# A change to a kernel

A Trainium2 kernel in raw Bass. Each change is traced through the code before it is run; then its result is given, and at the end why.

## The inputs

From the reference program:

~~~python
D_MODEL = 2048
BATCH = 1
SEQ = 256
DEPTH = 1
CTX_LEN = 256
GRID_W = 64
MIX_WIDTH = D_MODEL
HYENA_WIDTH = MIX_WIDTH // 2
HYENA_GROUPS = 8
HYENA_PROJ = 3 * HYENA_WIDTH
FILTER_BANDS = 16
FILTER_EMB = 1 + 2 * FILTER_BANDS
FILTER_HIDDEN = 64
FILTER_TARGET = 1e-2
FILTER_FAST_PCT = 0.3
FILTER_SLOW_PCT = 1.5
GLA_HEADS = 8
GLA_DV = (MIX_WIDTH - HYENA_WIDTH) // GLA_HEADS
GLA_DK = GLA_DV // 2
GLA_QK = GLA_HEADS * GLA_DK
GLA_V = GLA_HEADS * GLA_DV
GLA_RANK = 16
GLA_GATE_TAU = 16.0
GLA_CHUNK = 64
GLA_STATE_COLS = GLA_QK + GLA_V + 2 * GLA_RANK
GLA_PROJ = GLA_STATE_COLS + GLA_QK + GLA_V
IN_WIDTH = HYENA_PROJ + GLA_PROJ
D_FF = 5632
NORM_EPS = 1e-6
kernel_name = 'hybrid_hyena_gla_dit_block'
_drawn_inputs = setup_inputs
def setup_inputs(seed: int = 0) -> dict:
    key = jax.random.key(seed)
    ks = jax.random.split(key, 28)
    def nrm(k, shape, scale):
        return jax.random.normal(k, shape, jnp.float32) * scale
    d = D_MODEL
    return {
        'x': nrm(ks[0], (BATCH, SEQ, d), 1.0),
        'c': nrm(ks[1], (BATCH, d), 1.0),
        'ctx': nrm(ks[2], (BATCH, CTX_LEN, d), 1.0),
        'c_ctx': nrm(ks[3], (d,), 1.0),
        'w_mod': nrm(ks[4], (DEPTH, d, 6 * d), 0.5 * d ** -0.5),
        'b_mod': nrm(ks[5], (DEPTH, 6 * d), 0.02),
        'g_attn': 1.0 + nrm(ks[6], (DEPTH, d), 0.02),
        'w_in': nrm(ks[7], (DEPTH, d, IN_WIDTH), d ** -0.5),
        'hy_conv': nrm(ks[8], (DEPTH, 3, HYENA_PROJ), 3 ** -0.5),
        'hy_w1': nrm(ks[9], (DEPTH, FILTER_EMB, FILTER_HIDDEN), FILTER_EMB ** -0.5),
        'hy_b1': nrm(ks[10], (DEPTH, FILTER_HIDDEN), 0.1),
        'hy_freq': 1.0 + nrm(ks[11], (DEPTH, FILTER_HIDDEN), 0.02),
        'hy_w2': nrm(ks[12], (DEPTH, FILTER_HIDDEN, FILTER_HIDDEN), FILTER_HIDDEN ** -0.5),
        'hy_b2': nrm(ks[13], (DEPTH, FILTER_HIDDEN), 0.1),
        'hy_w3': nrm(ks[14], (DEPTH, FILTER_HIDDEN, 2 * HYENA_WIDTH), FILTER_HIDDEN ** -0.5),
        'hy_bias': nrm(ks[15], (DEPTH, HYENA_WIDTH), 0.5),
        'hy_out_g': 1.0 + nrm(ks[16], (DEPTH, HYENA_WIDTH), 0.02),
        'gla_wg_f': nrm(ks[17], (DEPTH, GLA_RANK, GLA_QK), GLA_RANK ** -0.5),
        'gla_bg_f': nrm(ks[18], (DEPTH, GLA_QK), 0.1),
        'gla_wg_b': nrm(ks[19], (DEPTH, GLA_RANK, GLA_QK), GLA_RANK ** -0.5),
        'gla_bg_b': nrm(ks[20], (DEPTH, GLA_QK), 0.1),
        'gla_out_g': 1.0 + nrm(ks[21], (DEPTH, GLA_DV), 0.02),
        'w_out': nrm(ks[22], (DEPTH, MIX_WIDTH, d), MIX_WIDTH ** -0.5),
        'g_ffn': 1.0 + nrm(ks[23], (DEPTH, d), 0.02),
        'ffn_w_up': nrm(ks[24], (DEPTH, d, 2 * D_FF), d ** -0.5),
        'ffn_conv': nrm(ks[25], (DEPTH, 3, 3, D_FF), 9 ** -0.5),
        'ffn_w_down': nrm(ks[26], (DEPTH, D_FF, d), D_FF ** -0.5),
        'g_final': 1.0 + nrm(ks[27], (d,), 0.02),
    }
def setup_inputs(seed=0):
    import zlib
    import numpy as np
    out = dict(_drawn_inputs(seed))
    spreads = {}
    factors = {'c_ctx': 3.357,
     'g_attn': 5.981,
     'hy_freq': 8.0,
     'hy_out_g': 8.0,
     'gla_wg_f': 3.255,
     'gla_bg_f': 8.0,
     'gla_wg_b': 2.834,
     'gla_bg_b': 8.0,
     'gla_out_g': 8.0,
     'g_ffn': 8.0,
     'g_final': 2.827}
    for name, (base, spread) in spreads.items():
        noise = np.random.default_rng([zlib.crc32(name.encode()), seed]).standard_normal(out[name].shape)
        drawn = base * np.exp(spread * noise) if base else spread * noise
        out[name] = jnp.asarray(drawn.astype(out[name].dtype))
    for name, factor in factors.items():
        out[name] = (out[name] * factor).astype(out[name].dtype)
    return out
~~~

## The kernel

This version passes the check below. Parts that the changes do not touch are left out, as marked.

~~~python
from contextlib import ExitStack
import numpy as np
import concourse.bass as bass
from concourse import mybir
ALU = mybir.AluOpType
ACT = mybir.ActivationFunctionType
AXX = mybir.AxisListType.X
F32 = mybir.dt.float32
F32R = mybir.dt.float32r
I32 = mybir.dt.int32
P = 128
D = 2048
T = 256
KT = D // P
HYW = 1024
HEADS, DK, DV, CH = 8, 64, 128, 64
RANK = 16
FF = 5632
FT = FF // P
# ... lines 20 to 24 left out
C_GV = C_K + HEADS * DK
C_R = C_GV + HEADS * DV
C_Q = C_R + 2 * RANK
C_G = C_Q + HEADS * DK
# ... lines 29 to 34 left out
G_R, G_Q, G_KV, G_G = 12, 13, 15, 18
# ... lines 36 to 40 left out
def quad_of(G):
    if G < G_KV:
        return QB + G
    if G < G_G:
        return QB + G_KV + 2 * (G - G_KV)
    return QB + G_KV + 6 + (G - G_G)
QC = quad_of(NGRP - 1) + 1
# ... lines 48 to 50 left out
NUP = FT // 2
NGATE = KT
V_C, V_CC, V_GA, V_GF, V_HB, V_HG, V_GG, V_FR, V_B1, V_B2 = 0, 16, 32, 48, 64, 72, 80, 81, 82, 83
V_BM, V_HC, V_FC = 84, 180, 252
# ... lines 55 to 74 left out
class Own:
    def __init__(self, eng, sem, base=0):
        self.eng, self.sem, self.n, self.base = eng, sem, 0, base
# ... lines 78 to 81 left out
    def wait(self, back=0):
        self.eng.wait_ge(self.sem, self.base + self.n - back)
def build(nc, a, out):
    with ExitStack() as ctx:
# ... lines 86 to 104 left out
        rs = at("rs", 131.875, [P, 4])
# ... lines 106 to 110 left out
        xtok = at("xtok", 48, [P, 2, D])
        ctok = at("ctok", 64, [P, 2, D])
# ... lines 113 to 121 left out
        junk = at("junk", 138, [P, D])
# ... lines 123 to 151 left out
        qt = at("qt", 170, [P, 4, T])
# ... lines 153 to 168 left out
        xm = at("xm", 138, [P, 2, D])
        gab = at("gab", 154, [P, D])
# ... lines 171 to 180 left out
        graw = at("graw", 16, [P, D])
        gacc = at("gacc", 40, [P, D])
        gsc = at("gsc", 132.1875, [P, 1])
        ssj = at("ssj", 48, [P, 512])
        gfb = at("gfb", 64, [P, D])
        gfin = at("gfin", 72, [P, D])
        dr = at("dr", 198, [P, 2, 2, 512])
        ft_ = at("ft_", 124, [P, 2, 512])
        ps = ctx.enter_context(nc.psum_tensor("ps", [P, 8, 512], F32))
        names = """conds ident_in packed packed1 packed2 consts_in sel_in mask_in x_in0 x_in1 ctx_in0 ctx_in1 fload w3_in decay_in fwd_in tables raw0 raw1 raw2 raw3 raw4 raw5 hi_ready lo_dve lo_pool pe_done
# ... lines 191 to 194 left out
            gx_ready hx_f32 hx_pool hx_hi_ready hx_ready hc_hi_ready hc_ready  mid_tap hy_evac z_done zt_ps zt_sb dft_ps cplx y_ps y2_done
            y3_done hsq_done hms_ps hln gln hrt_done hy_f32 hy_hi hy_mix  q_evac kv_act kv_dve g_evac red_ps red_sb
            wg_zero wg_in rT_ready rT_one la_ps la_exp la_done cum_ps exps pairs_in kdc u_ps sc_set states o_ps gsq_done gms_ps grt_done g_f32 g_prod g_hi g_mix scm_zero
            x_again ga_bias ga_ps ga_ready  wo_evac xm_done ssm rstd2 dg2 xt_ps h2_f32 h2_hi h2_ready
            ap_zero  a_evac conv_done silu_done act_f32 act_h act_ready
            gfin_in gf_bias gf_ps gf_ready  dn_evac dn_sum ssf rstd3 rinv rsum dn_mul xg epsok fin0 fin1 out_done""".split()
        S = {n: ctx.enter_context(nc.semaphore(n)) for n in names}
# ... lines 202 to 205 left out
        def piece(w, k0, kn, c0, cn):
            cols = slice(c0, c0 + cn) if isinstance(c0, int) else bass.ds(c0, cn)
# ... lines 208 to 220 left out
        def load_sub(sp, q, l, src, kn, cn):
            r, _ = place(q, l)
            if not isinstance(q, int):
                sp.wait_ge(S["pe_done"], q * 4 + l - 3)
            elif earlier(4 * q + l):
                sp.wait_ge(S["pe_done"], earlier(4 * q + l)[-1] + 1)
            sp.dma_start(raw[:, r, 0:kn * cn].rearrange("p (t c) -> p t c", t=kn), src).then_inc(RAW[r], 16)
        def round_sub(act, q, l, n=1024):
            r, count = place(q, l)
            act.wait_ge(RAW[r], count * 16)
            act.activation(hi[:, r, 0:n], raw[:, r, 0:n], ACT.Copy).then_inc(S["hi_ready"], 1)
        def rest_sub(eng, q, l, n=1024):
            r, _ = place(q, l)
            eng.wait_ge(S["hi_ready"], (q + l // 4) * 4 + l % 4 + 1)
            eng.tensor_tensor(lo[:, r, 0:n], raw[:, r, 0:n], hi[:, r, 0:n].bitcast(F32), ALU.subtract)\
                .then_inc(S["lo_dve" if l % 4 < 3 else "lo_pool"], 1)
        JOBS = [(quad_of(G), s, 128 if G == G_R else 1024) for G in range(NGRP) for s in range(subs_of(G))]
# ... lines 238 to 243 left out
        def rest_ahead(eng, n, pool=False):
            if n + LEAD < len(JOBS):
                q, l, size = JOBS[n + LEAD]
                if (l % 4 == 3) == pool:
                    rest_sub(eng, q, l, size)
# ... lines 249 to 256 left out
        def mod_chunk(m):
            return (3 * D, 3 * D + 1024, 4 * D, 4 * D + 1024, 2 * D, 2 * D + 1024, 5 * D, 5 * D + 1024)[m // 16]
# ... lines 259 to 267 left out
        def sub_src(G, s):
# ... lines 269 to 273 left out
            if G < G_KV:
                return piece(w_in, 4 * s, 4, C_Q + 256 * (G - G_Q), 256), 4, 256
# ... lines 276 to 279 left out
        def _(sp):
# ... lines 281 to 335 left out
            for G in range(NGRP):
                for s in range(subs_of(G)):
                    src, kn, cn = sub_src(G, s)
                    load_sub(sp, quad_of(G), s, src, kn, cn)
# ... lines 340 to 345 left out
                    if (G, s) == (G_Q + 1, 3):
                        sp.wait_ge(S["wg_zero"], 1)
                        for d, (w, b) in enumerate((("gla_wg_f", "gla_bg_f"), ("gla_wg_b", "gla_bg_b"))):
                            sp.dma_start(wg[RANK * d:RANK * d + RANK, d, :], a[w][0]).then_inc(S["wg_in"], 16)
                            sp.dma_start(wg[2 * RANK:NB, d, :], a[b]).then_inc(S["wg_in"], 16)
            for l in range(32):
                load_sub(sp, QC, l, piece(w_out, 2 * (l % 8), 2, 512 * (l // 8), 512), 2, 512)
                mod_loads(NB_SUBS + l - AFTER)
                if l == 5:
                    sp.wait_ge(S["o_ps"], 4)
                    sp.dma_start(xm[:, :, :], a["x"][0].rearrange("(t p) c -> p t c", p=P)).then_inc(S["x_again"], 16)
                    sp.dma_start(gab[:, :], b_mod[2 * D:3 * D].partition_broadcast(P)).then_inc(S["ga_bias"], 16)
            def up_loads(i, gate=False):
                for s in range(8):
                    if s == 3 and gate:
                        sp.wait_ge(S["gate_used"], i)
                        sp.dma_start(graw[:, :], w_mod[bass.ds(i * P - P, P), 5 * D:6 * D]).then_inc(S["gate_in"], 16)
                    load_sub(sp, QD + i * 2, s, piece(w_up, 4 * (s % 4), 4, i * 256 + FF * (s // 4), 256), 4, 256)
            up_loads(0)
            with sp.Fori(1, NGATE + 1) as i:
                up_loads(i, gate=True)
            with sp.Fori(NGATE + 1, NUP) as i:
                up_loads(i)
            for l in range(88):
                g, s = divmod(l, 22)
                load_sub(sp, QE, l, piece(w_down, 2 * s, 2, 512 * g, 512), 2, 512)
                if l == 1:
                    sp.wait_ge(S["pe_done"], 4 * QE)
# ... lines 374 to 380 stand in the diff
        def _(pe):
            def ch_sub(q, s, banks, x_hi, x_lo, operand=False, width=256):
                nt = max(1, width // P)
                m = min(P, width)
                r, _ = place(q, s)
                if operand:
                    pe.wait_ge(S["hx_ready"], 2 * (s + 1))
                    pe.wait_ge(S["hx_pool"], 2 * (s + 1))
                hi_in(pe, q, s)
                h = hi[:, r, 0:4 * width].rearrange("p (t c) -> p t c", t=4)
                l = lo[:, r, 0:4 * width].rearrange("p (t c) -> p t c", t=4)
                for k in range(4):
                    for j in range(nt):
                        w = h[:, k, j * P:j * P + m]
                        o = ps[0:m, banks[j], 0:T]
                        pe.matmul(o, w, x_hi[:, 4 * s + k, :], start=(s == 0 and k == 0), stop=False)
                        pe.matmul(o, w, x_lo[:, 4 * s + k, :], start=False, stop=False)
                lo_in(pe, q, s)
                for k in range(4):
                    for j in range(nt):
                        mm = pe.matmul(ps[0:m, banks[j], 0:T], l[:, k, j * P:j * P + m], x_hi[:, 4 * s + k, :],
                                       start=False, stop=(s == 3 and k == 3))
                mm.then_inc(S["pe_done"], 1)
            def tok_sub(q, l, s, last, tiles):
# ... lines 405 to 416 left out
                mm.then_inc(S["pe_done"], 1)
# ... lines 418 to 480 left out
            for g in range(8):
                for s in range(8):
# ... lines 483 to 498 left out
                    mm.then_inc(S["pe_done"], 1)
# ... lines 500 to 538 left out
            def dft_back(h):
                pe.wait_ge(S["cplx"], h + 1)
# ... lines 541 to 567 left out
            def pair_sums(p):
                cs = slice(P * p, P * p + P)
# ... lines 570 to 577 left out
                for d, tri in enumerate((K_TF, K_TB)):
                    for t in range(2):
                        pe.matmul(ps[:, 4, 256 * d + P * t:256 * d + P * t + P], la[:, d, t, cs], con[:, tri, :],
                                  start=True, stop=True)
                for d, tri in enumerate((K_SF, K_SB)):
                    for t in range(2):
                        pe.matmul(ps[:, 5, 256 * d + P * t:256 * d + P * t + P], con[:, tri, :], la[:, d, t, cs],
                                  start=True, stop=True)
                pe.matmul(ps[:, 6, 0:P], con[:, K_SC, :], la[:, 0, 2, cs], start=True, stop=False)
                pe.matmul(ps[:, 6, 0:P], con[:, K_AL, :], la[:, 0, 3, cs], start=False, stop=True)
                pe.matmul(ps[:, 6, P:2 * P], con[:, K_SC, :], la[:, 0, 3, cs], start=True, stop=True)
                pe.matmul(ps[:, 6, 2 * P:3 * P], con[:, K_PC, :], la[:, 1, 2, cs], start=True, stop=True)
                pe.matmul(ps[:, 6, 3 * P:4 * P], con[:, K_PC, :], la[:, 1, 3, cs], start=True, stop=False)
                pe.matmul(ps[:, 6, 3 * P:4 * P], con[:, K_AL, :], la[:, 1, 2, cs], start=False, stop=True)
                for t in range(2):
                    mm = pe.transpose(ps[:, 7, P * t:P * t + P], ktok[:, t, cs], ident())
                mm.then_inc(S["cum_ps"], 1)
            def pair_products(p):
# ... lines 596 to 614 left out
                for hh in range(2):
                    b = 7 if hh == 0 else 4
                    rr = slice(64 * hh, 64 * hh + 64)
# ... lines 618 to 622 left out
            def pair_out(p):
                pe.wait_ge(S["sc_set"], 8 * (p + 1))
                pe.wait_ge(S["states"], 8 * (p + 1))
                for hh in range(2):
                    rr = slice(64 * hh, 64 * hh + 64)
                    hcol = slice(DV * (2 * p + hh), DV * (2 * p + hh) + DV)
# ... lines 629 to 650 left out
            for G in range(NGRP):
                q = quad_of(G)
                pair = (2 * (G % 2), 2 * (G % 2) + 1)
                for s in range(subs_of(G)):
                    if s == 0:
# ... lines 656 to 661 left out
                        elif G == G_Q:
                            pe.wait_ge(S["hy_evac"], 24)
                        elif G == G_Q + 1:
                            pe.wait_ge(S["rT_ready"], 2)
                        elif G < G_G:
                            if G == G_KV:
                                pe.wait_ge(S["q_evac"], 2)
# ... lines 669 to 678 left out
                    if G == G_R:
# ... lines 680 to 696 left out
                        mm.then_inc(S["pe_done"], 1)
# ... lines 698 to 704 left out
                    for h, at5, at3, ay, am in ((0, (5, 0), (5, 3), (6, 3), (8, 0)), (1, (11, 0), (11, 3), (G_R, 3), (G_Q + 1, 0))):
# ... lines 706 to 756 left out
            for j in range(8):
                if j >= 4:
                    pe.wait_ge(S["h2_f32"], 2 * (j - 3))
                for i in range(2):
                    for t in range(2):
                        k = 2 * j + i
                        mm = pe.matmul(ps[:, 4 + j % 4, 256 * i + P * t:256 * i + P * t + P], xm[:, t, P * k:P * k + P],
# ... lines 764 to 766 left out
            def up_body(i, first):
                for s in range(8):
# ... lines 769 to 779 left out
                    l = lo[:, r, :].rearrange("p (t c) -> p t c", t=4)
                    for k in range(4):
                        for j in range(2):
                            o = ps[:, 2 * g + j, 0:T]
                            pe.matmul(o, h[:, k, j * P:j * P + P], hx_hi[:, 4 * r + k, :], start=(r == 0 and k == 0), stop=False)
                            pe.matmul(o, h[:, k, j * P:j * P + P], hx_lo[:, 4 * r + k, :], start=False, stop=False)
                    lo_in(pe, q, s)
                    for k in range(4):
                        for j in range(2):
                            mm = pe.matmul(ps[:, 2 * g + j, 0:T], l[:, k, j * P:j * P + P], hx_hi[:, 4 * r + k, :],
                                           start=False, stop=(r == 3 and k == 3))
                    mm.then_inc(S["pe_done"], 1)
            up_body(0, True)
            with pe.Fori(1, NGATE + 1) as i:
                up_body(i, False)
            pe.wait_ge(S["gate_used"], NGATE + 1)
            for c in range(4):
                mm = pe.matmul(ps[:, 4 + c, :], con[:, K_ONE, :], gacc[:, 512 * c:512 * c + 512], start=True, stop=True)
            mm.then_inc(S["gf_ps"], 1)
            with pe.Fori(NGATE + 1, NUP) as i:
                up_body(i, False)
            def act_of(x, t):
                return lambda k: x[:, k, P * t:P * t + P]
            for g in range(4):
                for s in range(22):
# ... lines 805 to 817 stand in the diff
        @block.scalar
        def _(act):
            def f(o, i, fn, sem, **kw):
                act.activation(o, i, fn, **kw).then_inc(S[sem], 1)
            act.wait_ge(S["cond_sb"], 1)
            f(sc[:, :, :], vec[:, 0:32].rearrange("p (a b) -> p a b", a=2), ACT.Silu, "sc_done")
            act.wait_ge(S["sc_done"], 1)
            act.wait_ge(S["cv_zero"], 1)
            for j in range(2):
                f(cvec[:, :, 2 * j], sc[:, j, :], ACT.Copy, "cv_hi")
            def turn_evac(t):
                act.wait_ge(S["xn_ps"], t + 1)
                f(xn[:, t, :], ps[:, 4 + t % 4, 0:T], ACT.Copy, "xn_act")
                f(cn[:, t, :], ps[:, 4 + t % 4, T:2 * T], ACT.Copy, "xn_act")
            def square_in(j):
                act.wait_ge(S[("x_in0", "x_in1", "ctx_in0", "ctx_in1")[j]], 16)
                if j:
                    act.wait_ge(S["sq_done"], j)
                act.activation(junk[:, :], (xtok, ctok)[j // 2][:, j % 2, :], ACT.Square, accum_out=ss[:, j:j + 1])\
                    .then_inc(S["sq_done"], 1)
            for l in range(64):
                round_sub(act, QA, l)
                if l == 6:
                    act.wait_ge(S["f1_arg"], 1)
                    f(h1[:, :], sr[:, :], ACT.Sin, "f1_sb")
# ... lines 843 to 847 left out
                if l == 38:
                    act.wait_ge(S["sq_done"], 4)
                    act.wait_ge(S["epsok"], 1)
                    f(rs[:, 0:4], ss[:, 0:4], ACT.Sqrt, "rstd_done", scale=1.0 / D, bias=eps[:, 0:1])
                n, odd = divmod(l - LAG - L_SPEC, 2)
                if odd and 0 <= n < 8:
                    part, j = divmod(n, 4)
                    act.wait_ge(S["kf_ps"], n + 1)
                    f((kre, kim)[part][:, j // 2, 512 * (j % 2):512 * (j % 2) + 512], ps[:, 4 + j, :], ACT.Copy, "kf_sb")
                c = l - LAG - L_NYQ
                if 0 <= c < 2:
                    act.wait_ge(S["kf_ps"], 9 + c)
                    act.wait_ge(S["kf_sb"], 8)
                    f(kim[0:1, 0, 512 * c:512 * c + 512], ps[0:1, 4 + c, :], ACT.Copy, "kf_sb")
# ... lines 862 to 864 left out
            def operand_hi(t, src, dst, j, sem):
                f(dst[:, t, :], src[:, t, :], ACT.Identity, sem, scale=gx[:, j, t:t + 1], bias=mcol[:, j, t:t + 1])
            def hy_mid(G):
# ... lines 868 to 880 left out
                act.wait_ge(S["pe_done"], 4 * (quad_of(G) + 1))
                for jj in range(2):
                    tile = col // P + 4 * half + 2 * jg + jj
                    f(dst[:, 2 * jg + jj, :], ps[:, 2 * (G % 2) + jj, 0:T], ACT.Copy, "mid_tap",
                      scale=vec[:, V_HC + 24 + tile:V_HC + 25 + tile])
            def hyena(h, step):
                if step == 0:
                    for t in range(2):
# ... lines 889 to 891 left out
                        f(zt[:, t, :], ps[:, 4 + t, :], ACT.Copy, "zt_sb")
# ... lines 893 to 895 left out
                if step == 2:
# ... lines 897 to 899 left out
                    f(rt[:, :, :], rt[:, :, :], ACT.Exp, "hrt_done", scale=-0.5)
                if step == 3:
                    act.wait_ge(S["hy_f32"], 4 * (h + 1))
                    f(hm_hi[:, 4 * h:4 * h + 4, :], bv[:, :, :], ACT.Copy, "hy_hi")
            def kv_evac(G):
                act.wait_ge(S["pe_done"], 4 * quad_of(G) + 8)
                if G == G_KV:
                    act.wait_ge(S["cplx"], 2)
                else:
                    act.wait_ge(S["hy_mix"], 2)
                for b in range(2):
                    dst = ktok[:, b, :] if G == G_KV else vtok[:, b, 512 * (G - G_KV - 1):512 * (G - G_KV)]
                    ins = act.activation(dst, ps[:, b, :], ACT.Copy)
                ins.then_inc(S["kv_act"], 1)
            def softplus(j):
# ... lines 915 to 919 left out
                f(ea[:, :], ea[:, :], ACT.Exp, "act_own", scale=-1.0)
                act.wait_ge(S["act_own"], 2 * j + 2)
                f(ea[:, :], ea[:, :], ACT.Ln, "la_exp", bias=1.0)
            def gla(slot):
                p, k = divmod(slot, 5)
                if k == 0 and p < 4:
# ... lines 926 to 928 left out
                    f(ke[:, :, :].rearrange(flat), ps[:, 4, :], ACT.Exp, "exps", scale=-1.0)
# ... lines 930 to 934 left out
                if k == 4 and p < 4:
# ... lines 936 to 938 left out
                    f(grt[:, :, :], grt[:, :, :], ACT.Exp, "grt_done", scale=-0.5)
                if slot % 4 == 2 and slot >= 6 and (slot - 6) // 4 < 4:
                    g = (slot - 6) // 4
                    act.wait_ge(S["pe_done"], 4 * (quad_of(G_G + g) + 1))
                    if g == 3:
                        act.wait_ge(S["g_mix"], 1)
                    z = (2 * g + 2) % 8
                    f(sg[:, z:z + 2, :], ps[:, 2 * (g % 2):2 * (g % 2) + 2, 0:T], ACT.Silu, "g_evac")
                if slot - 1 in PROD:
                    p = PROD[slot - 1]
                    act.wait_ge(S["g_prod"], p + 1)
                    f(gm_hi[:, 2 * p:2 * p + 2, :], sg[:, 2 * p:2 * p + 2, :], ACT.Copy, "g_hi")
            HYS = {(5, 2): (0, 0), (7, 3): (0, 1), (8, 1): (0, 2), (8, 3): (0, 3),
                   (11, 2): (1, 0), (G_Q + 1, 0): (1, 1), (G_Q + 1, 1): (1, 2), (G_Q + 1, 3): (1, 3)}
            for n in range(-LEAD, 0):
                round_ahead(act, n)
            act.wait_ge(S["vt_sb"], 3)
            act.wait_ge(S["gx_ready"], 4)
            act.wait_ge(S["xn_dve"], KT)
            act.wait_ge(S["xn_act"], KT)
            for G in range(NGRP):
                for s in range(subs_of(G)):
                    if G == 0:
                        for t in range(4 * s, 4 * s + 4):
                            operand_hi(t, xn, hx_hi, 0, "hx_hi_ready")
                    round_ahead(act, place_of[G, s])
                    if 1 <= G < 5:
                        operand_hi(4 * G - 4 + s, cn, hc_hi, 1, "hc_hi_ready")
                    if 1 <= G <= G_R and s == 2:
# ... lines 968 to 973 stand in the diff
                        softplus(s)
                    if (G, s) == (G_KV + 2, 0):
                        softplus(7)
                    if (G, s) == (G_KV + 2, 7):
                        gla(0)
                    if G >= G_G and (G, s) != (G_G, 0):
                        gla(4 * (G - G_G) + s)
            def ssq(g):
                for t in range(2):
                    act.wait_ge(S["xm_done"], 2 * g + t + 1)
                    if g + t:
                        act.wait_ge(S["ssm"], 2 * g + t)
                    act.activation(sqj[:, :], xm[:, t, 512 * g:512 * g + 512], ACT.Square,
                                   accum_out=ss[:, 4 * t + g:4 * t + g + 1]).then_inc(S["ssm"], 1)
            for g in range(4):
                for s in range(8):
                    round_ahead(act, NB_SUBS + 8 * g + s)
                    if g == 0:
                        gla(16 + s)
                    if g >= 1 and s == 3:
                        ssq(g - 1)
            for n in range(NB_SUBS + 32, len(JOBS) - LEAD):
                round_ahead(act, n)
            ssq(3)
            act.wait_ge(S["rsum"], 1)
            f(rs[:, 0:2], rs[:, 0:2], ACT.Sqrt, "rstd2", scale=1.0 / D, bias=eps[:, 0:1])
            for j in range(8):
                act.wait_ge(S["h2_f32"], 2 * j + 2)
                f(hx_hi[:, 2 * j:2 * j + 2, :], h2f[:, j % 2, :, :], ACT.Copy, "h2_hi")
# ... lines 1003 to 1005 left out
            def act_hi_of(i):
                act.wait_ge(S["act_f32"], i + 1)
                f(act_hi[:, bass.ds(i * 2, 2), :], a32[:, :, :], ACT.Copy, "act_h")
            def up_body(i, first):
                q = QD + i * 2
                for s in range(4 if first else 0, 8):
                    if s == 7:
                        act.wait_ge(S["pe_done"], q * 4 + 4)
                        if not first:
                            act.wait_ge(S["conv_done"], i)
                        for j in range(2):
                            f(ap[:, j, :, 1:65], ps[:, j, 0:T].rearrange("p (y x) -> p y x", y=4), ACT.Copy, "a_evac")
# ... lines 1018 to 1024 left out
            with act.Fori(1, NUP) as i:
                up_body(i, False)
            silu_of(NUP - 1)
            act_hi_of(NUP - 1)
            def ssq_e(g):
                for t in range(2):
                    act.wait_ge(S["dn_sum"], 2 * g + t + 1)
                    if g + t:
                        act.wait_ge(S["ssf"], 2 * g + t)
                    act.activation(ssj[:, :], xm[:, t, 512 * g:512 * g + 512], ACT.Square,
                                   accum_out=ss3[:, 4 * t + g:4 * t + g + 1]).then_inc(S["ssf"], 1)
            for l in range(88):
                if l == 0:
                    act.wait_ge(S["gf_ps"], 1)
                round_sub(act, QE, l)
                if l in (24, 46):
                    g = l // 22 - 1
                    act.wait_ge(S["pe_done"], 4 * QE + 22 * (g + 1))
                    if g == 0:
                        act.wait_ge(S["act_ready"], NUP)
                    for t in range(2):
                        f(dr[:, g, t, :], ps[:, 2 * g + t, :], ACT.Copy, "dn_evac")
                if l in (48, 54, 72):
                    ssq_e({48: 0, 54: 1, 72: 2}[l])
            ssq_e(3)
# ... lines 1050 to 1056 stand in the diff
            def sg_(ins, sem):
                ins.then_inc(S[sem], 1)
            def mod_unit(m):
                c, k = divmod(m, 16)
                src = mraw[:, m % 2, :]
                dst = acc[:, c % 2, :]
                dve.wait_ge(MOD[m % 2], 16 * (m // 2 + 1))
                if k == 0:
                    if 2 <= c < 6:
                        dve.wait_ge(S["red_ps"], c - 1)
                    sg_(dve.tensor_scalar(dst, src, sc[:, 0, k:k + 1], None, ALU.mult), "mod_used")
                else:
                    dve.wait_ge(S["mod_used"], m)
                    sg_(dve.scalar_tensor_tensor(dst, src, sc[:, 0, k:k + 1], dst, ALU.mult, ALU.add), "mod_used")
            sg_(dve.memset(eps[:, :], EPS), "epsok")
            dve.wait_ge(S["vt_ps"], 1)
            sg_(dve.tensor_copy(vec[:, 0:32], ps[:, 3, 0:32]), "cond_sb")
            dve.wait_ge(S["cv_hi"], 2)
            for j in range(2):
                sg_(dve.tensor_tensor(cvec[:, :, 2 * j + 1], sc[:, j, :], cvec[:, :, 2 * j].bitcast(F32), ALU.subtract),
                    "cv_ready")
            def sine_arg(src, b, sem):
                own(dve.tensor_scalar(sa[:, :], src, vec[0:HID, b:b + 1], vec[0:HID, V_FR:V_FR + 1], ALU.add, ALU.mult))
                own.wait()
                own(dve.tensor_scalar(sk[:, :], sa[:, :], 1.0 / (2 * np.pi), 12582912.0, ALU.mult, ALU.add))
# ... lines 1082 to 1084 left out
                own(dve.scalar_tensor_tensor(sr[:, :], sk[:, :], -6.28125, sa[:, :], ALU.mult, ALU.add))
                own.wait()
                own(dve.scalar_tensor_tensor(sr[:, :], sk[:, :], 6.28125 - 2 * np.pi, sr[:, :], ALU.mult, ALU.add))
# ... lines 1088 to 1093 left out
            def rows_out(g):
                dve.wait_ge(S["pe_done"], 8 * (g + 1))
# ... lines 1096 to 1098 left out
            def tap(j):
# ... lines 1100 to 1103 left out
                sg_(dve.tensor_tensor(taps[:, t, 512 * c:512 * c + 512], ps[:, 4 + j % 4, :],
                                      decay[:, t, 512 * (c % 2):512 * (c % 2) + 512], ALU.mult), "h3_sb")
            for l in range(64):
# ... lines 1107 to 1135 left out
                if l == 40:
                    dve.wait_ge(S["rstd_done"], 1)
                    own(dve.reciprocal(rs[:, 0:4], rs[:, 0:4]))
                    own.wait()
                    for j in range(4):
                        sg_(dve.tensor_scalar(diag[:, j, :], ident(), rs[:, j:j + 1], None, ALU.mult), "diag_ready")
# ... lines 1142 to 1151 left out
            for j in range(2):
                sg_(dve.scalar_tensor_tensor(gx[:, j, :], mcol[:, j, 16:32], 1.0, vec[:, V_GA:V_GA + 16], ALU.add, ALU.mult),
# ... lines 1154 to 1158 left out
            def operand_lo(t, src, dst, dst_hi, j, hi_sem, sem):
# ... lines 1160 to 1164 left out
                ins = dve.tensor_scalar(hf[:, b, :], src[:, t, :], gx[:, j, t:t + 1], mcol[:, j, t:t + 1], ALU.mult, ALU.add)
# ... lines 1166 to 1172 left out
            def hy_sides(G):
# ... lines 1174 to 1179 left out
                for jj in range(2):
                    o, src = dst[:, 2 * jg + jj, :], ps[:, 2 * (G % 2) + jj, :]
                    w = V_HC + col // P + 4 * half + 2 * jg + jj
                    own(dve.scalar_tensor_tensor(o[:, 1:T], src[:, 0:T - 1], vec[:, w:w + 1], o[:, 1:T], ALU.mult, ALU.add))
                for jj in range(2):
# ... lines 1185 to 1187 left out
                    sg_(dve.scalar_tensor_tensor(o[:, 0:T - 1], src[:, 1:T], vec[:, w:w + 1], o[:, 0:T - 1], ALU.mult, ALU.add),
                        "hy_evac")
            def spectra_product(h):
                cs = slice(512 * h, 512 * h + 512)
                dve.wait_ge(S["dft_ps"], h + 1)
                t0, t1 = tt[:, 0, :], tt[:, 1, :]
                for f in range(2):
                    re, im = ps[:, 4 + f, :], ps[:, 6 + f, :]
                    own(dve.tensor_tensor(t0, re, kre[:, f, cs], ALU.mult))
                    own(dve.tensor_tensor(t1, im, kim[:, f, cs], ALU.mult))
                    own(dve.tensor_tensor(yf[:, 2 + f, :], re, kim[:, f, cs], ALU.mult))
# ... lines 1199 to 1204 left out
                    own(dve.tensor_tensor(t0, im, kre[:, f, cs], ALU.mult))
# ... lines 1206 to 1211 left out
                    else:
                        sg_(dve.tensor_tensor(yf[:, 3, :], yf[:, 3, :], t0, ALU.add), "cplx")
            def hyena(h, step):
                if step == 0:
                    spectra_product(h)
                if step == 1:
                    dve.wait_ge(S["y_ps"], h + 1)
                    for j in range(4):
                        sg_(dve.scalar_tensor_tensor(bv[:, j, :], bv[:, j, :], vec[:, V_HB + 4 * h + j:V_HB + 4 * h + j + 1],
                                                     ps[:, 4 + j // 2, T * (j % 2):T * (j % 2) + T], ALU.mult, ALU.add), "y2_done")
                if step == 2:
                    dve.wait_ge(S["hrt_done"], h + 1)
                    for j in range(4):
                        sg_(dve.scalar_tensor_tensor(bv[:, j, :], bv[:, j, :], vec[:, V_HG + 4 * h + j:V_HG + 4 * h + j + 1],
                                                     rt[:, j, :], ALU.mult, ALU.mult), "hy_f32")
            def kv_evac(G):
                dve.wait_ge(S["pe_done"], 4 * quad_of(G) + 8)
# ... lines 1229 to 1242 left out
            def pair_in(p):
                dve.wait_ge(S["exps"], 4 * p + 4)
                for d in range(2):
                    sg_(dve.tensor_tensor(qe[:, d, :], qt[:, p, :], ep[:, d, :], ALU.mult), "pairs_in")
                for d in range(2):
                    sg_(dve.tensor_tensor(ke[:, d, :], ke[:, d, :], ps[:, 7, 0:T], ALU.mult), "pairs_in")
            def pair_mid(p):
# ... lines 1250 to 1252 left out
                for k in range(3):
                    for d, c, nxt, e in ((0, k, k + 1, CH * k + CH - 1), (1, 3 - k, 2 - k, CH * (3 - k))):
                        b, slot = u_slot(d, c)
                        dve.wait_ge(S["states"], 8 * p + 2 * k + d + 1)
                        sg_(dve.scalar_tensor_tensor(st[:, d, nxt, :], st[:, d, c, :], ep[:, d, e:e + 1],
                                                     ps[:, b, P * slot:P * slot + P], ALU.mult, ALU.add), "states")
                n = 8 * p
                for hh in range(2):
# ... lines 1261 to 1263 left out
                    for k in (0, 1):
                        r = slice(CH * k, CH * k + CH)
                        sg_(dve.tensor_copy(scm[r, hh, :, r], v[r, :, 1, r]), "sc_set")
                    for k in (0, 1):
                        r = slice(CH * k, CH * k + CH)
# ... lines 1269 to 1272 left out
            def pair_norm(p):
                dve.wait_ge(S["grt_done"], p + 1)
                sg_(dve.scalar_tensor_tensor(sg[:, 2 * p:2 * p + 2, :], ps[:, 5:7, 0:T], vec[:, V_GG:V_GG + 1], grt[:, :, :],
                                             ALU.mult, ALU.mult), "g_f32")
            def gla(slot):
# ... lines 1278 to 1282 left out
                        pair_mid(p)
                    if k == 4:
                        pair_norm(p)
                if slot in PROD:
                    p = PROD[slot]
                    z = (2 * p + 2) % 8
                    dve.wait_ge(S["g_evac"], p + 1)
                    dve.wait_ge(S["g_f32"], p + 1)
                    sg_(dve.tensor_tensor(sg[:, 2 * p:2 * p + 2, :], sg[:, 2 * p:2 * p + 2, :], sg[:, z:z + 2, :], ALU.mult),
                        "g_prod")
            HYS = {(6, 1): (0, 0), (7, 1): (0, 1), (8, 2): (0, 2), (G_R, 1): (1, 0), (G_Q, 1): (1, 1), (G_Q + 1, 2): (1, 2)}
            for G in range(NGRP):
                for s in range(subs_of(G)):
                    if G == 0:
                        for t in range(4 * s, 4 * s + 4):
                            operand_lo(t, xn, hx_lo, hx_hi, 0, "hx_hi_ready", "hx_ready")
                    rest_ahead(dve, place_of[G, s])
                    if 1 <= G < 5:
                        operand_lo(4 * G - 4 + s, cn, hc_lo, hc_hi, 1, "hc_hi_ready", "hc_ready")
                    if 1 <= G <= G_R and s == 2:
                        hy_sides(G - 1)
                    if (G, s) in HYS:
                        hyena(*HYS[G, s])
                    if (G, s) == (G_Q, 2):
# ... lines 1307 to 1317 stand in the diff
                        sg_(dve.memset(scm[:, :, :, :], 0.0), "scm_zero")
                        dve.wait_ge(S["scm_zero"], 1)
                    for m in MODS[G, s]:
                        mod_unit(m)
                    if G_KV <= G < G_G and s == 4:
                        red_out(1 + G - G_KV)
                    if (G, s) == (G_KV + 2, 4):
                        dve.wait_ge(S["red_sb"], 4)
                        own(dve.scalar_tensor_tensor(g2[:, :], m2[:, 16:32], 1.0, vec[:, V_GF:V_GF + 16], ALU.add, ALU.mult))
                    if G == G_KV + 1 and s < 7:
                        log_gate(s)
                    if (G, s) == (G_KV + 2, 0):
                        log_gate(7)
                    if G >= G_G:
                        gla(4 * (G - G_G) + s)
            def residual(g, gate, src, tmp, evac, done, get):
# ... lines 1334 to 1340 stand in the diff
                dve.wait_ge(S["pe_done"], 4 * QC + 8 * (g + 1))
                dve.wait_ge(S["x_again"], 16)
                dve.wait_ge(S["ga_ready"], 1)
                residual(g, gab, lambda t: ps[:, 2 * (g % 2) + t, :], wt, "wo_evac", "xm_done", 2 * g)
            for g in range(4):
                for s in range(8):
                    rest_ahead(dve, NB_SUBS + 8 * g + s)
                    if g == 0:
                        gla(16 + s)
                    if (g, s) == (0, 7):
                        dve.wait_ge(S["ga_ps"], 1)
                        dve.wait_ge(S["ga_bias"], 16)
                        sg_(dve.tensor_tensor(gab[:, :], ps[:, 4:8, :].rearrange("p a b -> p (a b)"), gab[:, :], ALU.add), "ga_ready")
                    if g >= 1 and s == 2:
                        wo_out(g - 1)
            for n in range(NB_SUBS + 32, len(JOBS) - LEAD):
                rest_ahead(dve, n)
            wo_out(3)
            dve.wait_ge(S["ssm"], 8)
            sg_(dve.tensor_reduce(rs[:, 0:2], ss[:, :].rearrange("p (t g) -> p t g", t=2), AXX, ALU.add), "rsum")
            dve.wait_ge(S["rstd2"], 1)
            own(dve.reciprocal(rs[:, 0:2], rs[:, 0:2]))
            own.wait()
            for t in range(2):
                sg_(dve.tensor_scalar(dg[:, t, :], ident(), rs[:, t:t + 1], None, ALU.mult), "dg2")
# ... lines 1366 to 1369 left out
            for j in range(8):
# ... lines 1371 to 1373 left out
                for i in range(2):
                    k = 2 * j + i
                    sg_(dve.tensor_scalar(h2f[:, j % 2, i, :], ps[:, 4 + j % 4, T * i:T * i + T], g2[:, k:k + 1],
                                          m2[:, k:k + 1], ALU.mult, ALU.add), "h2_f32")
# ... lines 1378 to 1381 left out
            def gate_of(i):
                dve.wait_ge(S["pe_done"], (QD + i * 2) * 4 + 8)
                dve.wait_ge(S["silu_done"], i + 1)
                if not (isinstance(i, int) and i == 0):
                    dve.wait_ge(S["act_ready"], i)
                sg_(dve.tensor_tensor(a32[:, :, :], ps[:, 2:4, 0:T], cv[:, :, :], ALU.mult), "act_f32")
            def act_lo_of(i):
                dve.wait_ge(S["act_h"], i + 1)
                sg_(dve.tensor_tensor(act_lo[:, bass.ds(i * 2, 2), :], a32[:, :, :],
                                      act_hi[:, bass.ds(i * 2, 2), :].bitcast(F32), ALU.subtract), "act_ready")
            K_OWN = 18
            before = own.n
            def conv(i, base):
# ... lines 1395 to 1399 left out
                for j in range(2):
                    c(dve.tensor_scalar(img[j], ap[:, j, :, 1:65], cwi[:, 4, j:j + 1], None, ALU.mult))
                order = [k for k in range(9) if k != 4]
                for k in order:
                    dy, dx = k // 3 - 1, k % 3 - 1
                    y0, y1 = max(0, -dy), 4 - max(0, dy)
                    for j in range(2):
                        c.wait(1)
                        ins = dve.scalar_tensor_tensor(img[j][:, y0:y1, :], ap[:, j, y0 + dy:y1 + dy, 1 + dx:65 + dx],
                                                       cwi[:, k, j:j + 1], img[j][:, y0:y1, :], ALU.mult, ALU.add)
# ... lines 1410 to 1414 left out
            def gate_piece(i):
                dve.wait_ge(S["gate_used"], i)
                sg_(dve.tensor_copy(gsc[:, :], sc[:, 0, bass.ds(i - 1, 1)]), "gate_scale")
                dve.wait_ge(S["gate_scale"], i)
                dve.wait_ge(S["gate_in"], i * 16)
                sg_(dve.scalar_tensor_tensor(gacc[:, :], graw[:, :], gsc[:, 0:1], gacc[:, :], ALU.mult, ALU.add), "gate_used")
            def up_body(i, first, piece):
                q = QD + i * 2
                for s in range(4 if first else 0, 8):
                    if s % 4 != 3:
                        rest_sub(dve, q, s)
                    if s == 2 and not first:
                        gate_of(i - 1)
                    if s == 4 and not first:
                        act_lo_of(i - 1)
                    if s == 5 and piece:
                        gate_piece(i)
                    if s == 6:
                        conv(i, i * K_OWN + before)
            up_body(0, True, False)
            up_body(1, False, True)
            with dve.Fori(2, NGATE + 1) as i:
                up_body(i, False, True)
            with dve.Fori(NGATE + 1, NUP) as i:
# ... lines 1439 to 1449 stand in the diff
                    src = lambda t: dr[:, g, t, :]
                else:
                    dve.wait_ge(S["pe_done"], 4 * QE + 22 * (g + 1))
                    src = lambda t: ps[:, 2 * (g % 2) + t, :]
                residual(g, gfb, src, ft_, "dn_mul", "dn_sum", 2 * g)
            for l in range(88):
                if l % 4 != 3:
                    rest_sub(dve, QE, l)
                if l == 4:
                    dve.wait_ge(S["gf_ps"], 1)
                    dve.wait_ge(S["gf_bias"], 16)
                    sg_(dve.tensor_tensor(gfb[:, :], ps[:, 4:8, :].rearrange("p a b -> p (a b)"), gfb[:, :], ALU.add), "gf_ready")
                    dve.wait_ge(S["gf_ready"], 1)
# ... lines 1463 to 1475 stand in the diff
                ins.then_inc(S[sem], 1)
            sg_(pool.memset(pack[:, 0, :], 0.0), "row0")
            sg_(pool.memset(cvec[:, :, :].bitcast(F32), 0.0), "cv_zero")
            for l in range(3, 64, 4):
                rest_sub(pool, QA, l)
                if l == 19:
                    pool.wait_ge(S["h3_sb"], 4)
                    sg_(pool.memset(taps[0:1, 0, HYW:2 * HYW], 0.0), "row0")
                    pool.wait_ge(S["row0"], 2)
            PSTEP = {(4, 3): (0, 0), (7, 3): (0, 1), (8, 3): (0, 2), (10, 3): (1, 0), (G_Q, 3): (1, 1), (G_Q + 1, 3): (1, 2)}
            def hyena(h, step):
                if step == 0:
                    pool.wait_ge(S["hy_evac"], 20 if h else 8)
                    sg_(pool.tensor_tensor(bv[:, :, :], bv[:, :, :], bx1[:, :, :], ALU.mult), "z_done")
                if step == 1:
                    pool.wait_ge(S["y2_done"], 4 * (h + 1))
                    pool.wait_ge(S["hy_evac"], 24 if h else 12)
                    sg_(pool.tensor_tensor(bv[:, :, :], bv[:, :, :], bx0[:, :, :], ALU.mult), "y3_done")
                if step == 2:
                    pool.wait_ge(S["hy_hi"], h + 1)
                    sg_(pool.tensor_tensor(hm_lo[:, 4 * h:4 * h + 4, :], bv[:, :, :],
                                           hm_hi[:, 4 * h:4 * h + 4, :].bitcast(F32), ALU.subtract), "hy_mix")
            def gla(slot):
                p, k = divmod(slot, 5)
                if k == 0 and p < 4:
                    pool.wait_ge(S["exps"], 4 * p + 4)
                    cs = slice(P * p, P * p + P)
                    for d in range(2):
                        sg_(pool.tensor_tensor(kd[:, d, :, :], kd[:, d, :, :], ktok[:, 0:2, cs], ALU.mult), "kdc")
                        sg_(pool.tensor_tensor(kc[:, d, :, :], kc[:, d, :, :], ktok[:, 2:4, cs], ALU.mult), "kdc")
# ... lines 1506 to 1510 left out
            for G in range(NGRP):
                for s in range(subs_of(G)):
# ... lines 1513 to 1520 left out
                    if (G, s) == (G_R, 3):
                        pool.wait_ge(S["cplx"], 2)
# ... lines 1523 to 1537 left out
            pool.wait_ge(S["pe_done"], 4 * QD)
            sg_(pool.memset(gacc[:, :], 0.0), "gate_used")
            rest_sub(pool, QD, 7)
            with pool.Fori(1, NUP) as i:
                rest_sub(pool, QD + i * 2, 3)
                rest_sub(pool, QD + i * 2, 7)
            for l in range(3, 88, 4):
                rest_sub(pool, QE, l)
                if l in (51, 59, 79):
                    g = {51: 0, 59: 1, 79: 2}[l]
                    cs = slice(512 * g, 512 * g + 512)
                    pool.wait_ge(S["gfin_in"], 16)
                    pool.wait_ge(S["ssf"], 2 * g + 2)
                    for t in range(2):
                        sg_(pool.tensor_tensor(xm[:, t, cs], xm[:, t, cs], gfin[:, cs], ALU.mult), "xg")
# ... lines 1553 to 1592 left out
def kernel(**inputs):
# ... lines 1594 to 1602 left out
    out = nc.dram_tensor("out_0", (1, T, D), F32, kind="ExternalOutput").ap()
    build(nc, aps, out)
    return run_bass_kernel_spmd(nc, [arrays], core_ids=[0]).results[0]["out_0"]
~~~

## The check

Each version is built for the chip and then run in the instruction-level simulator with its race detector on. The run must end, and the outputs must be finite and agree with the reference within bounds. A version can fail by a data race, a semaphore race, a deadlock, NaN or inf, wrong values, a read of memory that it has not written, or a refusal by the build. The simulator fills memory that was never written with NaN and refuses most reads of bytes that still belong to an earlier tile.

## Change 1, to the kernel above

~~~diff
--- before.py
+++ after.py
@@ -374,7 +374,7 @@
                     sp.dma_start(gfb[:, :], b_mod[5 * D:6 * D].partition_broadcast(P)).then_inc(S["gf_bias"], 16)
                     sp.dma_start(gfin[:, :], a["g_final"].partition_broadcast(P)).then_inc(S["gfin_in"], 16)
             for t in range(2):
-                sp.wait_ge(S[f"fin{t}"], 1)
+                sp.wait_ge(S[f"fin{t}"], 2)
                 sp.dma_start(out[0, P * t:P * t + P, :], xm[:, t, :]).then_inc(S["out_done"], 16)
             sp.wait_ge(S["out_done"], 32)
         @block.tensor
@@ -805,13 +805,13 @@
                     if s == 0:
                         if g == 0:
                             pe.wait_ge(S["a_evac"], 2 * NUP)
-                            pe.wait_ge(S["act_ready"], NUP - 1)
+                            pe.wait_ge(S["act_ready"], NUP - 2)
                         if g == 1:
                             pe.wait_ge(S["act_f32"], NUP)
                         if g >= 2:
                             pe.wait_ge(S["dn_evac"], 2 * (g - 1))
-                    if g == 0 and s == 21:
-                        pe.wait_ge(S["act_ready"], NUP)
+                    if g == 0 and s >= 20:
+                        pe.wait_ge(S["act_ready"], s + 1)
                     b0 = 2 * (g % 2)
                     tok_sub(QE, 22 * g + s, s, 21, [(b0 + t, act_of(act_hi, t), act_of(act_lo, t)) for t in range(2)])
         PROD = {6: 0, 10: 1, 14: 2, 20: 3}
@@ -968,6 +968,13 @@
                         hy_mid(G - 1)
                     if (G, s) in HYS:
                         hyena(*HYS[G, s])
+                    if (G, s) in ((G_Q + 1, 2), (G_Q + 2, 0)):
+                        j = G - G_Q - 1
+                        act.wait_ge(S["pe_done"], 4 * (quad_of(G_Q + j) + 1))
+                        if j == 0:
+                            act.wait_ge(S["cplx"], 2)
+                        b = 2 * ((G_Q + j) % 2)
+                        f(qt[:, 2 * j:2 * j + 2, :], ps[:, b:b + 2, 0:T], ACT.Copy, "q_evac", scale=DK ** -0.5)
                     if G_KV < G <= G_G and s == 0:
                         kv_evac(G - 1)
                     if G == G_KV + 1 and s < 7:
@@ -1050,7 +1057,8 @@
             act.wait_ge(S["rsum"], 2)
             f(rs[:, 2:4], rs[:, 2:4], ACT.Sqrt, "rstd3", scale=1.0 / D, bias=eps[:, 0:1])
             act.wait_ge(S["rinv"], 1)
-            f(xm[:, 0, :], xm[:, 0, :], ACT.Copy, "fin0", scale=rs[:, 2:3])
+            act.wait_ge(S["xg"], 6)
+            f(xm[:, 0, 0:3 * 512], xm[:, 0, 0:3 * 512], ACT.Copy, "fin0", scale=rs[:, 2:3])
         @block.vector
         def _(dve):
             own = Own(dve, S["dve_own"])
@@ -1307,11 +1315,6 @@
                         dve.wait_ge(S["pe_done"], 4 * (quad_of(G_R) + 1))
                         for b in range(2):
                             sg_(dve.tensor_copy(rT[0:32, T * b:T * b + T], ps[0:32, b, 0:T]), "rT_ready")
-                    if (G, s) in ((G_Q + 1, 2), (G_Q + 2, 0)):
-                        j = G - G_Q - 1
-                        dve.wait_ge(S["pe_done"], 4 * (quad_of(G_Q + j) + 1))
-                        b = 2 * ((G_Q + j) % 2)
-                        sg_(dve.tensor_scalar(qt[:, 2 * j:2 * j + 2, :], ps[:, b:b + 2, 0:T], DK ** -0.5, None, ALU.mult), "q_evac")
                     if G_KV < G <= G_G and s == 0:
                         kv_evac(G - 1)
                     if (G, s) == (G_G, 0):
@@ -1334,7 +1337,6 @@
                 cs = slice(512 * g, 512 * g + 512)
                 for t in range(2):
                     sg_(dve.tensor_tensor(tmp[:, t, :], src(t), gate[:, cs], ALU.mult), evac)
-                for t in range(2):
                     dve.wait_ge(S[evac], get + 1 + t)
                     sg_(dve.tensor_tensor(xm[:, t, cs], xm[:, t, cs], tmp[:, t, :], ALU.add), done)
             def wo_out(g):
@@ -1439,11 +1441,6 @@
                 up_body(i, False, False)
             gate_of(NUP - 1)
             act_lo_of(NUP - 1)
-            def fin_mul(g, eng):
-                cs = slice(512 * g, 512 * g + 512)
-                eng.wait_ge(S["ssf"], 2 * g + 2)
-                for t in range(2):
-                    eng.tensor_tensor(xm[:, t, cs], xm[:, t, cs], gfin[:, cs], ALU.mult).then_inc(S["xg"], 1)
             def dn_out(g):
                 if g < 2:
                     dve.wait_ge(S["dn_evac"], 2 * g + 2)
@@ -1463,13 +1460,16 @@
                 if l in (46, 52, 70):
                     dn_out({46: 0, 52: 1, 70: 2}[l])
             dn_out(3)
-            fin_mul(3, dve)
             sg_(dve.tensor_reduce(rs[:, 2:4], ss3[:, :].rearrange("p (t g) -> p t g", t=2), AXX, ALU.add), "rsum")
             dve.wait_ge(S["rstd3"], 1)
             sg_(dve.reciprocal(rs[:, 2:4], rs[:, 2:4]), "rinv")
             dve.wait_ge(S["rinv"], 1)
-            dve.wait_ge(S["xg"], 8)
-            sg_(dve.tensor_scalar(xm[:, 1, :], xm[:, 1, :], rs[:, 3:4], None, ALU.mult), "fin1")
+            dve.wait_ge(S["xg"], 6)
+            cut = 3 * 512
+            for t in range(2):
+                sg_(dve.scalar_tensor_tensor(xm[:, t, cut:D], xm[:, t, cut:D], rs[:, 2 + t:3 + t], gfin[:, cut:D],
+                                             ALU.mult, ALU.mult), f"fin{t}")
+            sg_(dve.tensor_scalar(xm[:, 1, 0:cut], xm[:, 1, 0:cut], rs[:, 3:4], None, ALU.mult), "fin1")
         @block.gpsimd
         def _(pool):
             def sg_(ins, sem):
~~~

### Trace

1. Hunks in order.
 - SP: the `fin0`/`fin1` waits go from 1 to 2 before the output DMAs of `xm[:, t, :]`.
 - PE, down projection: the `act_ready` wait at g=0, s=0 goes from NUP-1 to NUP-2. New waits of s+1 apply at s=20 and 21.
 - ACT: gains the two `q_evac` copies, PSUM banks 2,3 then 0,1 into `qt`, with a `cplx` wait for the first.
 - ACT tail: gains `xg` >= 6, and `fin0` shrinks to columns 0:1536 of `xm[:, 0]`.
 - DVE: loses the `q_evac` multiplies and their `pe_done` waits.
 - DVE `residual`: two loops over t merge into one.
 - DVE: loses `fin_mul`, which held a wait on `ssf` and two `xg` increments.
 - DVE tail: loses `fin_mul(3, dve)`, waits `xg` >= 6, and adds two `scalar_tensor_tensor` on columns 1536:2048 plus a `tensor_scalar` on columns 0:1536 of t=1.

2. Do the output waits match their increments? `fin0` gets one from ACT and one from DVE (t=0). `fin1` gets two from DVE (t=1 and the final `tensor_scalar`). Both waits need the full count of 2, so no partial combination satisfies them.

3. PE waits: FF/128 = 44, so NUP = 22. At g=0 sub s, `piece(w_down, 2 * s, 2, ...)` covers k-tiles 2s and 2s+1, the pair that `act_hi_of(s)` and `act_lo_of(s)` write. `act_ready` reaches i+1 after pair i. At s=0 the wait is 20, covering pairs 0..19 and so s=0..19. At s=20 it is 21 and at s=21 it is 22. `act_lo_of` waits for `act_h`, so `act_hi` is covered too. Banks 0,1 at g=0 are guarded by `a_evac` >= 44; banks 2,3 at g=1 by `act_f32` >= 22. The loosened wait is exact.

4. Moved q evacuation, PSUM side. G_Q = 13. For j=0, at (14, 2), `b` = 2 and `pe_done` covers group 13. For j=1, at (15, 0), `b` = 0 and it covers group 14. PE fills banks 0,1 during group 14 while ACT reads 2,3, and at G_KV PE waits `q_evac` >= 2 before going on. ACT may read PSUM; the [P, 2, 256] source over two banks has the same form as in the `sg` Silu, and the fp32 SBUF output is legal.

5. Does DVE still see `qt` before `pair_in` reads it? `pair_in` waits only for `exps` >= 4p+4. The `exps` values derive from PSUM that `pair_sums` writes and `cum_ps` announces. PE issued those after its `q_evac` >= 2 wait at G_KV. The chain is ACT `q_evac`, PE, `cum_ps`, ACT `exps`, DVE. The ACT wait in the omitted lines around `exps` is not printed, but nothing in the diff changes it.

6. Earlier owner of `qt`, bytes from 170 KiB: the layout lines are left out. The added `cplx` >= 2 means the second `spectra_product` has finished, at (G_R, 1) on DVE, earlier than (14, 2). Whether that names every earlier reader cannot be settled from the printed lines.

7. Deadlock around the move? At (15, 0), ACT waits for PE to end group 14. Its rounding runs LEAD jobs ahead, so all of group 14 is rounded, and ACT's last hyena step (14, 3) is already issued. ACT's existing `hy_mid` and `kv_evac` block in the same manner. No cycle shows.

8. Removed DVE `pe_done` waits for groups 13 and 14: could `rest_sub` overwrite a `lo` slot early? SP loads only after `pe_done`, ACT rounds after `RAW`, and DVE waits `hi_ready`, so slot reuse remains ordered through that chain. `kv_evac` and `log_gate` come later, and `kv_evac` waits on a larger `pe_done`.

9. `residual` in a merged loop: with get = 2g, t=0 multiplies (count 2g+1), waits 2g+1, and adds; t=1 waits 2g+2. Each multiply and add uses its own `tmp[:, t, :]`, and each add follows its semaphore. `done` still counts two per g. This closes.

10. `xg` count: Pool makes two per g for g = 0, 1, 2, six in all. Both new waits ask for 6, the entire total. `gfin` on DVE is covered because Pool waited `gfin_in` >= 16 before its products, and DVE waits `xg` before reading `gfin`. The `scalar_tensor_tensor` has two SBUF tensors at partition 0 and a [P, 1] scalar, a form already used in the kernel.

11. Waits lost with `fin_mul(3, dve)`: the removed body had `eng.wait_ge(S["ssf"], 2 * g + 2)`, which for g=3 is `ssf` >= 8 on DVE. It stood immediately before the `rsum` reduction. `ssf` counts ACT's squares: `ssq_e(g)` makes two per g, writing `ss3[:, 4 * t + g]`. `ssq_e(3)` writes columns 3 and 7 and brings the count to 7, then 8.

12. Does another line still order that read? After the change DVE runs `dn_out(3)`, then `tensor_reduce(rs[:, 2:4], ss3[:, :]...)`. For g=3, `dn_out` waits `pe_done`, and `residual` waits `dn_mul` 7 and 8; none derives from ACT's squares for g=3. The dependence runs the other way: `ssq_e(3)` waits `dn_sum` >= 7 and 8, raised by the two adds DVE completes just before the reduction. The waits on `rstd3`, `rinv` and `xg` all come later on DVE, and `xg` concerns only g <= 2.

13. By hand at the end: DVE's add for t=1 raises `dn_sum` to 8 and the reduction follows on DVE at once. ACT can start the square for t=1 only when it sees 8, and column 7 comes from its accumulator after 512 elements. DVE reads columns 0..7 while ACT writes 3 and 7, with no edge between them. Engines order only through semaphores, as the Trainium skill's architecture page states. Were the read early on a chip, whatever columns 3 and 7 held would feed `rs`, so wrong values would be a consequence.

14. Weighing: steps 2 to 5 and 7 to 10 close, and step 6 rests on hidden layout. Step 12 leaves an unordered ACT write and DVE read of `ss3` on every schedule, since the only wait was removed with `fin_mul`. The race detector is expected to report this first, ahead of any bad value in the outputs.

Verdict before the run: it fails with a data race (chance of passing: 4 in 100).

### Result

The version failed with a data race.

~~~text
RaceCondition: Single-core race (core 0)
READ(ss3_66) without proper synchronization with prior op WRITE(ss3_66) which is Activation instruction #748, but this READ is only synchronized with Activation instructions through #747.
Prior Instruction I-8311 : ACT Activation wait:S[ssf]>=6 out=[dt.float32@ssj_144_set:[[512, 128], [1, 512]], dt.float32@ss3_66_set+3:[[8, 128], [1, 1]]] in=[dt.float32@xm_129_set+1536:[[4096, 128], [1, 512]], 0, 1, 0] func=ActivationFunctionType.Square  update:S[ssf]++1
Current Instruction I-10178 : DVE TensorReduce out=[dt.float32@rs_65_set+2:[[4, 128], [1, 2]]] in=[dt.float32@ss3_66_set:[[8, 128], [4, 2], [1, 4]]] op=AluOpType.add axis=AxisListType.X  update:S[rsum]++1
~~~

## Trying a fix

Step 12 found it. ACT's I-8311 (#748) is `ssq_e(3)`, t=0, writing `ss3` column 3; DVE's I-10178 is the `rsum` reduction, ordered only through #747. Removing `fin_mul(3, dve)` removed `ssf` >= 8, which DVE needs before that reduction, covering column 7 too.

~~~diff
--- before.py
+++ after.py
@@ -1461,4 +1461,5 @@
                     dn_out({46: 0, 52: 1, 70: 2}[l])
             dn_out(3)
+            dve.wait_ge(S["ssf"], 8)
             sg_(dve.tensor_reduce(rs[:, 2:4], ss3[:, :].rearrange("p (t g) -> p t g", t=2), AXX, ALU.add), "rsum")
             dve.wait_ge(S["rstd3"], 1)
~~~

Eight is the whole count of `ssf`, so both last squares are finished before the reduction. ACT needs only `dn_sum` 7 and 8, raised by DVE adds before the new wait, so no cycle arises. The wait also orders the in-place products on columns 1536:2048 after ACT's reads and DVE's adds. The remaining risk is a fault in the rewritten tail beyond this point; its `fin0`, `fin1` and `xg` counts close. Chance of passing: 93 in 100.

The patched version passed the check.

The run confirms that waiting for all eight increments of `ssf` cures the race, and the check reported no second fault behind it; the patched version was not run on a chip. Besides `dn_sum` 7 and 8, `ssq_e(3)` also waits for ACT's own `ssf` 6 and 7, which need nothing that comes after the new wait on DVE. The order added is what the reduction needs. It gives up starting the reduction before ACT's squares end, an overlap that was never legal, and keeps every other part of the change. The remaining hunks passed together, so none is proven alone.

## Why change 1 failed

A semaphore path from DVE to ACT does not order DVE's later read behind ACT's write; a wait on the writer's count does. The rule follows from what the Trainium skill's architecture page states, that engines synchronize only through semaphores, and the two runs bear it out. Before the change, the wait inside `fin_mul(3, dve)` protected the reduction as well as the products.

On a chip, not run, the reduction could likewise read columns 3 and 7 early and corrupt `rs`, so harm is real there.

The trace in hindsight. The verdict was right. Steps 11 and 12 decided it and hold.

Step 6 rested on the left-out layout, step 5 on the unseen place where `pair_sums` is called and on hidden `exps` lines, and step 7 on the left-out `round_ahead`. The patched version passed with the moved q evacuation, the loosened `act_ready` waits and the merged `residual` loop unchanged, so the check found no fault in those.

To carry over. When a helper is removed because its arithmetic moves elsewhere, list each wait inside it and check whether later instructions on that queue, or on queues that wait for it, relied on it; here the reduction over `ss3` had no `ssf` wait of its own.
